# A change to a kernel

A Trainium2 kernel in raw Bass. Each change is traced through the code before it is run; then its result is given, and at the end why.

## The inputs

From the reference program:

~~~python
D_MODEL = 1024
BATCH = 1
SEQ = 512
DEPTH = 1
CHUNK = 64
SB_BLOCK = 128
SB_HEADS = 8
SB_HEAD_DIM = 64
SB_WIDTH = SB_HEADS * SB_HEAD_DIM
RET_HEADS = 8
RET_QK_DIM = 64
RET_V_DIM = 128
RET_QK_WIDTH = RET_HEADS * RET_QK_DIM
RET_V_WIDTH = RET_HEADS * RET_V_DIM
IN_COLS = 3 * SB_WIDTH + 2 * RET_QK_WIDTH + 2 * RET_V_WIDTH
N_BRANCHES = 2
ROPE_BASE = 10000.0
N_GROUPS = 4
EXPERTS_PER_GROUP = 4
N_EXPERTS = N_GROUPS * EXPERTS_PER_GROUP
TOP_K_IN_GROUP = 2
D_FF_EXPERT = 512
EPS = 1e-6
HEAD_DIM = 64
MIX_WIDTH = D_MODEL
N_HEADS_A = (MIX_WIDTH // 2) // HEAD_DIM
N_HEADS_B = (MIX_WIDTH // 2) // HEAD_DIM
D_NOPE = HEAD_DIM
D_ROPE = HEAD_DIM // 2
KV_RANK = 2 * HEAD_DIM
V_DIM = HEAD_DIM
IDX_HEADS = 8
IDX_DIM = HEAD_DIM
TOPK_MAX = 256
Q_BLOCK = 128
DILATED_PATTERNS = ((128, 1), (512, 4), (2048, 16))
CROSS_HEADS = 4
CROSS_HEAD_DIM = D_MODEL // CROSS_HEADS
MEM_TOKENS = 256
D_FF = 4 * D_MODEL
ROPE_THETA = 10000.0
NORM_EPS = 1e-6
_drawn_inputs = setup_inputs
def setup_inputs(seed=0):
    out = dict(first_inputs(seed))
    for name, value in second_inputs(seed + 1).items():
        if name != "x":
            out[name + "_2"] = value
    return out
def setup_inputs(seed=0):
    import zlib
    import numpy as np
    out = dict(_drawn_inputs(seed))
    spreads = {}
    factors = {'b_gate': 3.686,
     'ret_norm_g': 3.066,
     'b_group_router': 3.861,
     'b_expert_router': 4.508,
     'norm_mix_g_2': 3.004,
     'kv_norm_g_2': 8.0,
     'norm_cross_g_2': 8.0,
     'norm_mem_g_2': 8.0,
     'norm_mlp_g_2': 9.664,
     'norm_final_g_2': 7.425}
    for name, (base, spread) in spreads.items():
        noise = np.random.default_rng([zlib.crc32(name.encode()), seed]).standard_normal(out[name].shape)
        drawn = base * np.exp(spread * noise) if base else spread * noise
        out[name] = __import__('jax').numpy.asarray(drawn.astype(out[name].dtype))
    for name, factor in factors.items():
        out[name] = (out[name] * factor).astype(out[name].dtype)
    return out
~~~

## The kernel

This version passes the check below. Parts that the changes do not touch are left out, as marked.

~~~python
import numpy as np
import concourse.bass as bass
from concourse import mybir
F32 = mybir.dt.float32
FR = mybir.dt.float32r
I32 = mybir.dt.int32
U32 = mybir.dt.uint32
ACT = mybir.ActivationFunctionType
ALU = mybir.AluOpType
AX = mybir.AxisListType
P = 128
D = 1024
S = 512
KT = D // P
TB = S // P
HEADS = 8
HD = 64
RV = 128
NG, NE = 4, 16
NR = NG + NE
FF = 512
MEM = 256
CH_HEADS, CH_DIM = 4, 256
# ... lines 24 to 34 left out
SEG = {512: 0, 384: 512, 128: 896, 256: 1024}
SPAN = 1280
# ... lines 37 to 43 left out
LAYERS = [("sb_q", 2), ("sb_k", 2), ("sb_v", 2), ("ret_v", 4), ("ret_q", 2), ("ret_k", 2),
          ("gate_sb", 4), ("sb_out", 2), ("ret_g", 4), ("gate_ret", 4), ("ret_out", 4), ("out", 4),
# ... lines 46 to 59 left out
def build(nc, d):
    BASE = 16512
    def at(name, kb, shape, dt=F32):
        return nc.alloc_sbuf_tensor_at(name, shape, dt, offset=BASE + int(kb * 1024))
    def sem(name):
        return nc.alloc_semaphore(name)
# ... lines 66 to 77 left out
    before = at("before", 130, [P, P])
# ... lines 79 to 93 left out
    def load_chunk(sp, c, i=0):
# ... lines 95 to 123 left out
    def dense_sync(sp, name, after=None):
# ... lines 125 to 132 left out
    def dense_pool(pool, name, after=None, halves_first=False):
# ... lines 134 to 221 left out
    class Norm:
        def __init__(self, tag, x, gain, temps_kb, n_tok=S, hi=None, lo=None, out=None, bank=0,
# ... lines 224 to 230 left out
            if sums:
                self.sq = [at(f"{tag}_sq{b}", kb, [P, n_tok])
                           for b, kb in enumerate((temps_kb, temps_kb + w) + more_sq)]
# ... lines 234 to 329 left out
    def link(dve, ins):
        steps["dve"] += 1
        ins.then_inc(dve_step, 1)
# ... lines 333 to 376 left out
    tri_r, minus_r, ident_r, hide_r = (at(n, 140 + i / 2, [P, P], FR)
                                       for i, n in enumerate(("neg_tri_r", "neg_ones_r", "ident_r", "hide_r")))
# ... lines 379 to 503 left out
    Z = [flat[:, 1536 * b:1536 * b + SPAN] for b in range(2)]
# ... lines 505 to 519 left out
    def sticks_tensor(pe):
# ... lines 521 to 532 left out
        def scores(h):
# ... lines 534 to 536 left out
            for j in range(TB):
                o, n = span(j)
                pe.matmul(Z[h % 2][:, o:o + n], sb_k[r:r + HD, h // 2, j * P:(j + 1) * P],
                          sb_q[r:r + HD, h // 2, j * P:S], start=(j != 3), stop=False, skip_group_check=True)
            for j in range(TB):
                o, n = span(j)
                mm = pe.matmul(Z[h % 2][:, o:o + P], ident_r[:, :], hide_r[:, :], start=False, stop=True,
                               skip_group_check=True)
            mm.then_inc(z_done, 1)
        def logs(h):
            for part, ready in ((l_hi, l_high), (l_lo, l_low)):
                pe.wait_ge(ready, h + 1)
                for j in range(TB):
                    o, n = span(j)
                    mm = pe.matmul(Z[h % 2][:, o:o + n], tri_r[:, :], part[:, o:o + n],
                                   start=False, stop=True, skip_group_check=True)
                for j in range(TB):
                    o, n = span(j)
                    for j2 in range(j + 1, TB):
                        o2, n2 = span(j2)
                        mm = pe.matmul(Z[h % 2][:, o + n - n2:o + n], minus_r[:, :], part[:, o2:o2 + n2],
# ... lines 558 to 586 left out
    def sticks_vector(dve):
# ... lines 588 to 590 left out
        def size(h):
# ... lines 592 to 594 left out
            dve.tensor_scalar(za[h % 2][:, :].bitcast(I32), Z[h % 2].bitcast(I32), 0x7fffffff, None, ALU.bitwise_and)               .then_inc(z_abs, 1)
        def softplus(h):
            dve.wait_ge(z_ln, h + 1)
            dve.scalar_tensor_tensor(out=za[h % 2][:, :], in0=Z[h % 2], scalar=0.0, in1=za[h % 2][:, :],
# ... lines 599 to 629 left out
    def sticks_scalar(act):
# ... lines 631 to 638 left out
        def weights(h):
# ... lines 640 to 642 left out
            act.activation(zw[h % 2][:, :], Z[h % 2], ACT.Exp).then_inc(w_done, 1)
        def high(p):
            act.wait_ge(y_done, p + 1)
            act.activation(y_hi[:, p, :], psum[:, 6, :], ACT.Copy).then_inc(y_high, 1)
        act.preload_act_table_set("natural_log_exp_and_others")
        log1p(0)
        logs_high(0)
        split_at = {min(h for h in range(HEADS) if UPTO_V[h] >= 4 * (b + 1)): b for b in range(4)}
        for h in range(HEADS):
            if h + 1 < HEADS:
                log1p(h + 1)
            if h >= 2 and h % 2 == 0:
                high(h // 2 - 1)
            weights(h)
            if h + 1 < HEADS:
                logs_high(h + 1)
            if h in split_at:
                split_hi(act, V_C + 2 + split_at[h], V_T + 4 * (split_at[h] + 1))
        high(HEADS // 2 - 1)
    gate = at("gate", 160, [P, KT, S])
    mix = gate
    ret_q = at("ret_q", 144, [P, 4, S])
    ret_k = at("ret_k", 152, [P, 4, S])
    rotated, moved = sem("rotated"), [sem(f"rotated_moved{b}") for b in range(2)]
    rot_counts = {"rotated": 0, "moved": [0, 0]}
    class Rotary:
        def __init__(self, tag, temps_kb, layers):
            self.t = [[at(f"{tag}_t{b}{n}", temps_kb[b] + 2 * n, [P, S]) for n in range(4)] for b in range(2)]
            self.first, self.added, self.free, n = {}, [], [], rot_counts
            for name, pairs, moves in layers:
                self.first[name] = len(self.added)
                for _ in range(pairs):
                    b = len(self.added) % 2
                    n["rotated"] += 2
                    self.added.append(n["rotated"])
                    n["moved"][b] += 16 * moves
                    self.free.append((moved[b], n["moved"][b]) if moves else (rotated, self.added[-1]))
        def wait(self, eng, name, q):
            u = self.first[name] + q
            for v in (u - 1, u):
                eng.wait_ge(*self.free[v])
        def vector(self, dve, name, pairs, first=0, cos=cos64, sin=sin64):
            dve.wait_ge(bank_free, FIRST_TILE[name] + 2 * first + 4)
            for q in range(first, first + pairs):
                u = self.first[name] + q
                t = self.t[u % 2]
                t0 = FIRST_TILE[name] + 2 * q
                a, b = psum[:, t0 % 4, :], psum[:, (t0 + 1) % 4, :]
                dve.wait_ge(tile_done, t0 + 2)
                if u >= 2:
                    dve.wait_ge(*self.free[u - 2])
                dve.tensor_tensor(t[0][:, :], a, cos[:, :], ALU.mult)
                dve.tensor_tensor(t[3][:, :], a, sin[:, :], ALU.mult).then_inc(bank_free, 1)
                dve.tensor_tensor(t[1][:, :], b, sin[:, :], ALU.mult)
                dve.tensor_tensor(t[2][:, :], b, cos[:, :], ALU.mult).then_inc(bank_free, 1)
        def pool(self, pool, name, q):
            t = self.t[(self.first[name] + q) % 2]
            pool.wait_ge(bank_free, FIRST_TILE[name] + 2 * q + 2 + 4)
            pool.tensor_tensor(t[0][:, :], t[0][:, :], t[1][:, :], ALU.subtract).then_inc(rotated, 1)
            pool.tensor_tensor(t[2][:, :], t[2][:, :], t[3][:, :], ALU.add).then_inc(rotated, 1)
        def move_narrow(self, sp, name, out):
            u = self.first[name]
            sp.wait_ge(rotated, self.added[u])
            for h in range(HEADS):
                for half in range(2):
                    r = HD * (1 - h % 2) + 16 * half
                    sp.dma_start(out[r:r + 16, h, :], self.t[u % 2][2 * half][16 * h:16 * h + 16, :])\
                      .then_inc(moved[u % 2], 16)
        def move(self, sp, name, out, q, heads=4):
            u = self.first[name] + q
            sp.wait_ge(rotated, self.added[u])
            for h in range(heads):
                for half in range(2):
                    r = HD * (h % 2) + 32 * half
                    sp.dma_start(out[r:r + 32, 2 * q + h // 2, :], self.t[u % 2][2 * half][32 * h:32 * h + 32, :])\
                      .then_inc(moved[u % 2], 16)
    rot1 = Rotary("rot1", (88, 104), [("ret_q", 2, 8), ("ret_k", 2, 8)])
    names3 = ("ret_v", "ret_q", "ret_k", "gate_sb", "sb_out")
    def gate_sync(sp):
        for name in names3:
            to = {"ret_q": ret_q, "ret_k": ret_k}.get(name)
# ... lines 724 to 729 stand in the diff
    def gate_scalar(act):
        for name in ("ret_q", "ret_k"):
            dense_act(act, name)
        dense_act(act, "gate_sb", lambda e, i, j, bank: e.activation(
            gate[:, bass.ds(4 * i + j, 1), :], psum[:, bank:bank + 1, :], ACT.Sigmoid,
            bias=cols[:, bass.ds(4 * i + j + COLS["bgate"], 1)]).then_inc(bank_free, 1))
        dense_act(act, "sb_out")
    def gate_vector(dve):
        def gated(e, i, j, bank):
            e.wait_ge(tile_done, FIRST_TILE["sb_out"] + j + 1)
            e.tensor_tensor(mix[:, j, :], psum[:, bank, :], gate[:, j, :], ALU.mult).then_inc(bank_free, 1)
        rot1.vector(dve, "ret_q", 2)
        rot1.vector(dve, "ret_k", 2)
        dve.wait_ge(bank_free, FIRST_TILE["sb_out"] + 4)
        dense_vector(dve, "sb_out", gated)
    def gate_tensor(pe):
        dense_pe(pe, "ret_q", x_hi, x_lo)
        dense_pe(pe, "ret_k", x_hi, x_lo)
# ... lines 748 to 758 stand in the diff
    HEADS_NORMED_LATE = 4
    def retention_first_decays(sp):
# ... lines 761 to 770 stand in the diff
        def scores(p):
            if p >= 1:
                pe.wait_ge(rp_done, 2 * p)
            for j in range(TB):
                o, n = span(j)
                for h in (2 * p, 2 * p + 1):
                    r = HD * (h % 2)
                    mm = pe.matmul(Z[h % 2][:, o:o + n], ret_k[r:r + HD, p, j * P:(j + 1) * P],
                                   ret_q[r:r + HD, p, j * P:S], start=(j != 3), stop=True, skip_group_check=True)
            mm.then_inc(rs_done, 1)
        def values(h):
            pe.wait_ge(rp_done, h + 1)
            if h >= 2:
                pe.wait_ge(rr_done, h - 1)
            for j in range(TB):
                o, n = span(j)
                mm = pe.matmul(psum[:, 6 + h % 2, S - n:S], ret_v[:, j, h * RV:(h + 1) * RV],
                               prod[h % 3][:, o:o + n], start=(j == 0), stop=(j == TB - 1), skip_group_check=True)
            mm.then_inc(rv_done, 1)
        def mean_square(h):
            pe.wait_ge(rsq_done, h + 1)
            pe.matmul(psum[:, 6 + h % 2, :], ones[:, :], ret_sq[h % 2][:, :], start=True, stop=True)\
              .then_inc(rm_done, 1)
        scores(0)
        for h in range(HEADS):
            values(h)
            if h % 2 == 0 and h + 2 < HEADS:
                scores(h // 2 + 1)
            if h >= 1:
                mean_square(h - 1)
        mean_square(HEADS - 1)
    def retention_norm(dve, h):
        dve.wait_ge(rr_done, h + 1)
        dve.reciprocal(ret_rms[h][:, :], ret_rms[h][:, :]).then_inc(ri_done, 1)
        dve.wait_ge(ri_done, h + 1)
        dve.scalar_tensor_tensor(out=ret_y[:, h, :], in0=ret_y[:, h, :], scalar=col("ret", h),
                                 in1=ret_rms[h][:, :], op0=ALU.mult, op1=ALU.mult).then_inc(ry_done, 1)
# ... lines 808 to 819 stand in the diff
        decayed(4)
        decayed(5)
        retention_norm(dve, 0)
        decayed(6)
        decayed(7)
        for h in range(1, HEADS - HEADS_NORMED_LATE):
            retention_norm(dve, h)
    def retention_scalar(act):
        for h in range(HEADS + 1):
            if h < HEADS:
                act.wait_ge(rv_done, h + 1)
                act.activation(ret_y[:, h, :], psum[:, 6 + h % 2, :], ACT.Copy).then_inc(rc_done, 1)
                if h >= 2:
                    act.wait_ge(rm_done, h - 1)
                act.activation(ret_sq[h % 2][:, :], psum[:, 6 + h % 2, :], ACT.Square).then_inc(rsq_done, 1)
            if h >= 1:
                act.wait_ge(rm_done, h)
                act.activation(ret_rms[h - 1][:, :], psum[:, 6 + (h - 1) % 2, :], ACT.Sqrt, scale=1.0 / RV,
                               bias=col("eps")).then_inc(rr_done, 1)
    g_tmp = [at(f"g_tmp{b}", 144 + 2 * b, [P, S]) for b in range(4)]
    gate2 = at("gate2", 190, [P, KT, S])
    m_tmp = [at(f"m_tmp{b}", 152 + 2 * b, [P, S]) for b in range(4)]
    g_mul, g_hi, g_lo, m_add, m_hi, m_lo = (
        sem("mix_" + n) for n in ("gated", "gated_high", "gated_low", "sum", "high", "low"))
    mem = at("mem", 176, [P, KT, MEM])
    mem_landed = sem("mem_landed")
    m_high = at("mem_hi", 88, [P, KT, MEM], FR)
    m_low = at("mem_lo", 104, [P, KT, MEM], FR)
    m_rows = [nc.dram_tensor(f"mem_rows_{n}", [P, KT, MEM], F32).ap() for n in ("hi", "lo")]
    m_stored = sem("mem_rows_stored")
    norm_mem = Norm("norm_mem", mem, "mem", 184, n_tok=MEM, hi=m_high, lo=m_low, bank=7, rstd_kb=140, y_kb=141)
    norm2 = Norm("norm2", res, "ffn", 184, deferred=True)
    hn = at("hn", 144, [P, KT, S])
    hn_ready = sem("hn_ready")
    names5 = ("ret_g", "gate_ret", "ret_out", "out")
    def mix_sync(sp):
        sp.wait_ge(rv_done, HEADS)
        sp.dma_start(mem[:, :, :], d["mem"]).then_inc(mem_landed, 16)
        for name in names5[:-1]:
            dense_sync(sp, name)
        sp.wait_ge(m_lo, KT)
        for t, n in ((w_router[:, :, :], "w_router"), (b_router[:, :], "b_router"), (ranks[:, :], "ranks"),
                     (firsts[:, :], "firsts"), (dest[:, :], "dest"), (list_rows[:, :], "empty")):
            sp.dma_start(t, d[n]).then_inc(r_in, 16)
        dense_sync(sp, "out")
        norm_mem.wait_split(sp)
        sp.dma_start(m_rows[0], m_high[:, :, :].bitcast(F32)).then_inc(m_stored, 16)
        sp.dma_start(m_rows[1], m_low[:, :, :].bitcast(F32)).then_inc(m_stored, 16)
    def mix_gpsimd(pool):
        for name in names5:
            dense_pool(pool, name)
    def mix_scalar(act):
        t0, c0 = FIRST_TILE["ret_g"], FIRST_CHUNK["ret_g"]
        def high(t):
            act.wait_ge(g_mul, t + 1)
            act.activation(y_hi[:, t, :], g_tmp[t % 4][:, :], ACT.Copy).then_inc(g_hi, 1)
        act.wait_ge(bank_free, t0 + 4)
        for t in range(KT):
            act.wait_ge(tile_done, t0 + t + 1)
            if t >= 4:
                act.wait_ge(g_lo, t - 3)
            act.activation(g_tmp[t % 4][:, :], psum[:, (t0 + t) % 4, :], ACT.Silu).then_inc(bank_free, 1)
            if t % 2 == 1:
                split_hi(act, c0 + 2 + t // 2, t0 + t + 1)
            if t >= 1:
                high(t - 1)
        high(KT - 1)
        norm_mem.act_sum(act, lambda e, kt: e.wait_ge(mem_landed, 16), root=False)
        dense_act(act, "gate_ret", lambda e, i, j, bank: e.activation(
            gate2[:, bass.ds(4 * i + j, 1), :], psum[:, bank:bank + 1, :], ACT.Sigmoid,
            bias=cols[:, bass.ds(4 * i + j + COLS["bgate"] + KT, 1)]).then_inc(bank_free, 1))
        norm_mem.act_root(act)
        t0, c0 = FIRST_TILE["ret_out"], FIRST_CHUNK["ret_out"]
        for t in range(KT):
            act.wait_ge(m_add, t + 1)
            act.activation(x_hi[:, t, :], mix[:, t, :], ACT.Copy).then_inc(m_hi, 1)
            if t % 2 == 1:
                split_hi(act, c0 + 2 + t // 2, t0 + t + 1)
        norm_mem.act_split(act)
        residual_act(act, "out", norm2, root=False, gained=lambda t: act.activation(
# ... lines 900 to 954 left out
    def small(name, shape, dt=F32):
        t = at("r_" + name, _small[0], shape, dt)
        _small[0] += (int(np.prod(shape[1:])) * 4 + 31) // 32 * 32 / 1024
# ... lines 958 to 1152 left out
    def route_vector(dve):
# ... lines 1154 to 1164 left out
        for q in range(TB):
            ins = dve.scalar_tensor_tensor(out=lg[:, q, :], in0=psum[:, 6, q * NR:(q + 1) * NR],
                                           scalar=tok_rstd[:, q:q + 1], in1=b_router[:, :], op0=ALU.mult, op1=ALU.add)
        link(dve, ins)
# ... lines 1169 to 1176 left out
        for q in range(TB):
            ins = dve.tensor_tensor(ml4[:, q], ml4[:, q], wide(gpen[:, q, :], [P, NG, 4], 2), ALU.add)
        link(dve, ins)
# ... lines 1180 to 1190 left out
        for k in range(2):
            ins = dve.tensor_tensor(pick[:, k], psum[:, 6, 0:TB * NE].rearrange("p (q e) -> p q e", e=NE),
                                    eoh[:, k], ALU.mult)
        link(dve, ins)
        for k in range(2):
            ins = dve.tensor_reduce(rank[:, k, :], pick[:, k], AX.X, ALU.add)
        link(dve, ins)
# ... lines 1198 to 1209 left out
        for v in range(TB):
            ins = dve.tensor_tensor(list_hot[:, :, v, :], tagged[:, :, :, :].rearrange("p k q e -> p (k q) e"),
                                    wide(in_window[:, :, v], [P, 2 * TB, NE], 2), ALU.mult)
        ins.then_inc(hot_done, 1)
# ... lines 1214 to 1260 left out
    vm_hi, vm_lo = (at(f"v_mem_in_{n}", 16 + 8 * i, [P, KT, MEM], FR) for i, n in enumerate(("hi", "lo")))
    vc_out = [at(f"v_mem{m}", kb, [P, D]) for m, kb in enumerate((140, 92))]
# ... lines 1263 to 1455 left out
    yrow = [[at(f"yrow{k}{q}", kb + 4 * q, [P, D]) for q in range(TB)] for k, kb in enumerate((32, 160))]
# ... lines 1457 to 1462 left out
    r12_inv, esum = (at(f"end_{n}", 88 + 2 * i, [P, S]) for i, n in enumerate(("rms12", "mean")))
# ... lines 1464 to 1613 left out
    relu = [at(f"relu{b}", kb, [P, S]) for b, kb in enumerate((183, 197))]
    KV_SUMMED, KV_ROOTED, KV_INVERTED, KV_NORMED = 1, 2, 3, 4
    kv_sq, kv_rms, kv_rstd = (at(f"kv_{n}", 183 + 2 * i, [P, S]) for i, n in enumerate(("sq", "rms", "rstd")))
# ... lines 1617 to 1687 left out
    def project_scalar(act):
# ... lines 1689 to 1701 left out
        for q in range(TB):
            ins = act.activation(w_eff[:, q, :], psum[:, 5, q * HEADS:(q + 1) * HEADS], ACT.Copy,
                                 scale=tok_r12[:, q:q + 1])
        ins.then_inc(wi_ready, 1)
# ... lines 1706 to 1718 left out
        for src, r, odd in ((k_both, HD, 0), (k_r, 0, 1)):
            for h in range(odd, HEADS, 2):
                ins = act.activation(k_a[r:r + 32, h, :], src[r:r + 32, :], ACT.Copy)
        ins.then_inc(ql_read, 1)
# ... lines 1723 to 1727 left out
    def project_vector(dve):
        dve.wait_ge(proj_in, 80)
        dve.wait_ge(r12_done, 1)
        for table in (cos_k, sin_k):
            ins = dve.tensor_tensor(table[:, :], table[:, :], r12[:, :], ALU.mult)
        link(dve, ins)
# ... lines 1734 to 1765 left out
        for u, (qt, h, o, n) in enumerate(INDEX):
# ... lines 1767 to 1796 left out
    def project_tensor(pe):
# ... lines 1798 to 1819 left out
        rot2.wait(pe, "q_idx", 1)
# ... lines 1821 to 1824 left out
        for u, (qt, h, o, n) in enumerate(INDEX):
# ... lines 1826 to 1846 left out
    smax, snmax, ssum, sinv = ([at(f"{n}{b}", 78 + (3 * i + b) / 32, [P, TB]) for b in range(3)]
                               for i, n in enumerate(("smax", "snmax", "ssum", "sinv")))
# ... lines 1849 to 1861 left out
    def attend_tensor(pe):
# ... lines 1863 to 1915 left out
        rot2.wait(pe, "k_b", 1)
# ... lines 1917 to 1927 left out
    def attend_vector(dve):
# ... lines 1929 to 1932 left out
        def softmax(h, part):
# ... lines 1934 to 1947 left out
            for qt in blocks:
                n = P * (qt + 1)
                ins = dve.tensor_reduce(smax[b][:, qt:qt + 1], score[b][:, SEG[n]:SEG[n] + n], AX.X, ALU.max)
            link(dve, ins)
# ... lines 1952 to 1973 left out
    def attend_scalar(act):
# ... lines 1975 to 1977 left out
        def exp(h, part):
# ... lines 1979 to 1981 left out
            for qt in ((3,), (2, 1, 0))[part]:
                n = P * (qt + 1)
                ins = act.activation(score[b][:, SEG[n]:SEG[n] + n], score[b][:, SEG[n]:SEG[n] + n], ACT.Exp,
                                     bias=snmax[b][:, qt:qt + 1], scale=scale, accum_out=ssum[b][:, qt:qt + 1])
            if part:
                ins.then_inc(s_exp, 1)
        def copy_t(h):
            if h >= 3:
                act.wait_ge(av_done, COUNTED + (h - 3) // 2 + 1)
            for part, (lo, hi) in enumerate(((0, S), (S, SPAN))):
# ... lines 1992 to 2011 left out
    def attend_gpsimd(pool):
        for h in range(A_HEADS):
            b = h % 3
            pool.wait_ge(s_inv, COUNTED + h + 1)
            for qt in (2, 1, 0):
                n, o = P * (qt + 1), SEG[P * (qt + 1)]
                ins = pool.tensor_scalar(score[b][:, o:o + n], score[b][:, o:o + n], sinv[b][:, qt:qt + 1], None, ALU.mult)
            ins.then_inc(s_norm_pool, 1)
# ... lines 2020 to 2026 left out
    cmx, cnm, csm, cin = ([at(f"{n}{b}", 192 + (4 * i + b) / 32, [P, TB]) for b in range(2)]
                          for i, n in enumerate(("cmax", "cnmax", "csum", "cinv")))
    cv_low = sem("cross_values_low")
    cs_done, cs_max, cs_exp, cs_norm, ct_done2, ct_read2, cv_done, cv_high = (
        rp_done, rv_done, rc_done, rsq_done, rm_done, rr_done, ri_done, ry_done)
# ... lines 2032 to 2043 left out
    def cross_stage_scalar(act):
        residual_act(act, "out2", norm_cross, root=False, gained=lambda t: norm_cross.high_gained(act, t))
        def exp(h):
            act.wait_ge(cs_max, COUNTED + h + 1)
            for q in range(TB):
                ins = act.activation(cs[h % 2][:, q, :], cross_z[h % 2][:, 256 * q:256 * (q + 1)], ACT.Exp, bias=cnm[h % 2][:, q:q + 1], scale=CH_DIM ** -0.5,
                                     accum_out=csm[h % 2][:, q:q + 1])
            ins.then_inc(cs_exp, 1)
        dense_act(act, "q_cross", hooks={0: lambda: norm_cross.act_root(act), 1: lambda: exp(0), 2: lambda: exp(1)})
        def copy_t(h):
# ... lines 2054 to 2056 left out
            for m in range(MEM // P):
                ins = act.activation(ct[h % 2][:, m, :], psum[:, m, :], ACT.Copy)
            ins.then_inc(ct_read2, 1)
# ... lines 2060 to 2306 left out
def _layout(v):
# ... lines 2308 to 2318 left out
    parts = {
        "sb_q": w_in[:, o[0]:o[1]], "sb_k": w_in[:, o[1]:o[2]], "sb_v": w_in[:, o[2]:o[3]],
        "gate_sb": wg[:, :D], "sb_out": a["w_sb_out"][0],
        "ret_q": w_in[:, o[3] + rh], "ret_k": w_in[:, o[4] + rh], "ret_v": w_in[:, o[5]:o[6]],
# ... lines 2323 to 2364 left out
    decay = np.exp(log_gamma[:, None, None] * dist) * seen * HD ** -0.5
# ... lines 2366 to 2376 left out
    return {
# ... lines 2378 to 2391 left out
        "decay": decay.astype(f32), "dil_bias": dil_bias.astype(f32), "causal": causal.astype(f32),
# ... lines 2393 to 2410 left out
~~~

## The check

Each version is built for the chip and then run in the instruction-level simulator with its race detector on. The run must end, and the outputs must be finite and agree with the reference within bounds. A version can fail by a data race, a semaphore race, a deadlock, NaN or inf, wrong values, a read of memory that it has not written, or a refusal by the build. The simulator fills memory that was never written with NaN and refuses most reads of bytes that still belong to an earlier tile.

## Change 1, to the kernel above

~~~diff
--- before.py
+++ after.py
@@ -724,6 +724,8 @@
             dense_sync(sp, name, after=to and (lambda b: rot1.move(sp, name, to, b)))
             if name == "ret_v":
                 retention_first_decays(sp)
+            if name == "gate_sb":
+                retention_more_decays(sp)
     def gate_gpsimd(pool):
         for name in names3:
             dense_pool(pool, name, after=(lambda e, i, b: rot1.pool(e, name, b)) if name in rot1.first else None)
@@ -748,11 +750,13 @@
         dense_pe(pe, "gate_sb", x_hi, x_lo)
         dense_pe(pe, "sb_out", y_hi, y_lo, kts=4, norm=Parts(y_low))
     prod = [at(f"ret_prod{b}", kb, [P, SPAN]) for b, kb in enumerate((176, 181, 139))]
-    dec = [at(f"decay{b}", 186 + 2 * b, [P, S]) for b in range(2)]
+    dec = [at(f"decay{b}", kb, [P, S]) for b, kb in enumerate((186, 188, 110, 108))]
+    DECAY_AT = (0, 1, 2, 3, 0, 1, 2, 0)
+    DECAY_NTH = (1, 1, 1, 1, 2, 2, 2, 3)
     ret_y = at("ret_y", 80, [P, KT, S])
     ret_sq = [at(f"ret_sq{b}", 134.5 + 2 * b, [P, S]) for b in range(2)]
     ret_rms = [at(f"ret_rms{h}", 96 + 2 * h, [P, S]) for h in range(HEADS)]
-    r_landed = [sem(f"decay_landed{b}") for b in range(2)]
+    r_landed = [sem(f"decay_landed{b}") for b in range(4)]
     rs_done, rp_done, rv_done, rc_done, rsq_done, rm_done, rr_done, ri_done, ry_done = (
         sem("ret_" + n) for n in ("scores", "decayed", "values", "copied", "squared", "summed", "rooted", "inverted",
                                   "normed"))
@@ -761,10 +765,14 @@
         sp.wait_ge(y_done, HEADS // 2)
         for h in range(2):
             sp.dma_start(dec[h][:, :], d["decay"][h]).then_inc(r_landed[h], 16)
+    def retention_more_decays(sp):
+        rot1.wait(sp, "ret_k", 1)
+        for h in range(2, 4):
+            sp.dma_start(dec[h][:, :], d["decay"][h]).then_inc(r_landed[h], 16)
     def retention_sync(sp):
-        for h in range(2, HEADS):
-            sp.wait_ge(rp_done, h - 1)
-            sp.dma_start(dec[h % 2][:, :], d["decay"][h]).then_inc(r_landed[h % 2], 16)
+        for h, b in ((4, 0), (5, 1), (6, 2), (7, 0)):
+            sp.wait_ge(rp_done, 5 if h == 7 else h - 3)
+            sp.dma_start(dec[b][:, :], d["decay"][h]).then_inc(r_landed[b], 16)
     def retention_tensor(pe):
         rot1.wait(pe, "ret_k", 1)
         pe.wait_ge(bank_free, FIRST_TILE["ret_g"] + 4)
@@ -808,12 +816,12 @@
     def retention_vector(dve):
         def decayed(h):
             dve.wait_ge(rs_done, h // 2 + 1)
-            dve.wait_ge(r_landed[h % 2], 16 * (h // 2 + 1))
+            dve.wait_ge(r_landed[DECAY_AT[h]], 16 * DECAY_NTH[h])
             if h >= 3:
                 dve.wait_ge(rv_done, h - 2)
             for j in range(TB):
                 o, n = span(j)
-                ins = dve.tensor_tensor(prod[h % 3][:, o:o + n], Z[h % 2][:, o:o + n], dec[h % 2][:, 0:n], ALU.mult)
+                ins = dve.tensor_tensor(prod[h % 3][:, o:o + n], Z[h % 2][:, o:o + n], dec[DECAY_AT[h]][:, 0:n], ALU.mult)
             ins.then_inc(rp_done, 1)
         for h in range(4):
             decayed(h)
~~~

### Trace

1. Diff inventory.
 - `gate_sync`: a call `retention_more_decays(sp)` after the `gate_sb` chunks and before `sb_out`.
 - `dec`: two tiles at 186 and 188 become four, adding 110 and 108 KiB, 2 KiB each. `DECAY_AT` and `DECAY_NTH` are new tables.
 - `r_landed`: two semaphores become four.
 - `retention_more_decays`: waits on `rot1.wait(sp, "ret_k", 1)`, then loads heads 2 and 3 into `dec[2]` and `dec[3]`.
 - `retention_sync`: loads only heads 4 to 7, into slots 0, 1, 2, 0, with new `rp_done` thresholds.
 - `decayed`: its wait and its operand are indexed through the tables.

2. Addresses. A [128, 512] fp32 tile takes 2 KiB per partition, so `dec[2]` is 110..112 and `dec[3]` is 108..110. `rot1` has `temps_kb` (88, 104), so its `t[1]` tiles start at 104, 106, 108 and 110: `dec[3]` lies on `t[1][2]` and `dec[2]` on `t[1][3]`. `ret_rms[h]` starts at `96 + 2 * h`: `dec[3]` is also `ret_rms[6]`, and `dec[2]` is `ret_rms[7]`. `m_low` covers 104..112 as well. `ret_y` (80..96), `prod` (176..181, 181..186, 139..144) and `ret_q`/`ret_k` (144..160) do not touch the new bytes.

3. Can the first loads of heads 2 and 3 overtake the rotary use? Units: ret_q gives u=0,1; ret_k gives u=2,3. The constructor gives `moved[0]` 128 then 256 and `moved[1]` 128 then 256. `wait(sp, "ret_k", 1)` has u=3 and waits on `free[2]` = (moved[0], 256) and `free[3]` = (moved[1], 256). Each move set is 4 heads × 2 halves × 16 = 128, so 256 is the full total and every move out of `t[1]` has finished.

4. `t[1][3]` is never moved by DMA; its last reader is Pool's `t[2] + t[3]`. That instruction increments `rotated`, and `move` has `sp.wait_ge(rotated, self.added[u])` with added = 8 for u=3, before its DMAs. The Vector writes of `t` precede Pool through `bank_free`. The completed moves therefore stand behind every rotary access to 108..112.

5. Does SP block on something that only SP can supply later? The ret_k moves are passed as `after=` to `dense_sync` for ret_k; the lambda reads the loop's `name` and `to`, so it only makes sense called within that iteration, before gate_sb. The body of `dense_sync` is left out. The moves depend on ret_k chunks, which SP has loaded by then. Gate_sb chunks are also issued before the new wait, and the loads of the later `dense_sync` for sb_out are merely delayed. No printed producer of `moved` or `rotated` waits on sb_out, so this wait can be met.

6. The tables by hand, with loads per slot. Slot 0: heads 0, 4, 7, waits 16, 32, 48. Slot 1: heads 1, 5, waits 16, 32. Slot 2: heads 2, 6, waits 16, 32. Slot 3: head 3, wait 16. `DECAY_AT` (0,1,2,3,0,1,2,0) and `DECAY_NTH` (1,1,1,1,2,2,2,3) give exactly these values.

7. Could two loads of one slot be in flight, so that a count of 32 is met by mixed increments? The Trainium skill's page on DMA says two DMAs in flight sharing a semaphore can satisfy a wait before the earlier one has landed. Head 4 waits for `rp_done` 1, meaning `decayed(0)` ended, which itself waited for slot 0's 16. Head 5 needs 2, after slot 1's 16. Head 6 needs 3, after slot 2's 16. Head 7 needs 5, and `decayed(4)` waited for slot 0's 32. Each slot has one load at a time.

8. The same thresholds protect the old data: slot 0 is overwritten by head 4 after `decayed(0)` and by head 7 after `decayed(4)`; slots 1 and 2 after `decayed(1)` and `decayed(2)`. `rp_done` sits on the last of four multiplies of one in-order Vector queue. Head 7 written with the general form `h - 3` would give 4, too early for `decayed(4)`; the explicit 5 avoids this.

9. Does SP's order stall Vector? `decayed(4)` needs head 4, released at rp 1; `decayed(5)` and `decayed(6)` need releases at 2 and 3; `decayed(7)` needs release at 5. `retention_norm(dve, 0)` between them needs `rr_done` 1, reached through `values(0)`, `values(1)` and `mean_square(0)`, none of which needs decay 6 or 7. SP's sequence 1, 2, 3, 5 is increasing, so it runs through to `rv_done` 8.

10. The overlap with `ret_rms`. ScalarE writes `ret_rms[6]` after `rm_done` 7. That comes from `mean_square(6)`, which waited `rsq_done` 7; that square waited `rv_done` 7; `values(6)` waited `rp_done` 7. Thus `decayed(3)`, the only reader of `dec[3]`, is done. `ret_rms[7]` needs `rm_done` 8, reached only after `rp_done` 8, so `decayed(6)` and its load are done. Lower `ret_rms` tiles end at 108.

11. `m_low` shares 104..112. Its writer is left out, but `ret_rms[4..7]` already hold those bytes later than any decay access, so an ordering after their reads covers `dec` too. Other tenants of 108..112 between the rotary and the norms cannot be seen in the omitted lines.

12. Legality: `tensor_tensor` still multiplies a PSUM `Z` by an SBUF tile at partition 0, one PSUM input, width n ≤ 512. The DMAs keep their shapes. Two more semaphores are allocated against the 256 on the core, of which some are reserved; the total and any later reuse of `r_landed` are left out.

13. Weighing. The riskiest new access is the DMA into `dec[3]`/`dec[2]` over live rotary temporaries; `rot1.wait(sp, "ret_k", 1)` closes it, and the `rp_done`→`rv_done`→`rsq_done`→`rm_done` chain closes the later `ret_rms` overwrite. The remaining doubt is in unseen semaphore totals and unseen tenants. The forecast is a pass.

Verdict before the run: it passes the check (chance of passing: 88 in 100).

### Result

The version passed the check. It also gave the right result on a Trainium2 chip.

## Why change 1 passed

A near version deadlocked:

~~~text
DeadlockException: Deadlock detected!
simulate(): machine quiescent with 16 timeline(s) still parked — deadlock:
  core 0 I-11809: parked on SemWait { wait: SyncWait { sync_type: semaphore, id: 103, ant_name: Some("lo_ready"), wait_mode: sem_ge_reg, wait_value: None, wait_reg: Some("PE_tmp_6950") }, receive_overhead_ns: 12 }
  core 0 I-1296: parked on SemWait { wait: SyncWait { sync_type: semaphore, id: 105, ant_name: Some("bank_free"), wait_mode: sem_ge_imm, wait_value: Some(42), wait_reg: None }, receive_overhead_ns: 35 }
[cut]
~~~

From that version to this one:

~~~diff
--- before.py
+++ after.py
@@ -725,4 +725,6 @@
             if name == "ret_v":
                 retention_first_decays(sp)
+            if name == "gate_sb":
+                retention_more_decays(sp)
     def gate_gpsimd(pool):
         for name in names3:
@@ -764,4 +766,5 @@
         for h in range(2):
             sp.dma_start(dec[h][:, :], d["decay"][h]).then_inc(r_landed[h], 16)
+    def retention_more_decays(sp):
         rot1.wait(sp, "ret_k", 1)
         for h in range(2, 4):
~~~

The easiest place to break is the point on SP's queue where it waits before loading heads 2 and 3. `dec[3]` (108 KiB) and `dec[2]` (110 KiB) lie on rotary temporaries `t[1][2]` and `t[1][3]`, so their loads stand behind `rot1.wait(sp, "ret_k", 1)`, which holds until both `moved` semaphores reach 256. SP itself issues the DMAs that supply those increments, in `rot1.move` for ret_q and ret_k.

The rule, from the code, is that a queue must not wait for increments that only its own later instructions start. Here `retention_more_decays(sp)` is called under `if name == "gate_sb"`, after ret_q and ret_k in `names3`.

In the near version the same wait stood in `retention_first_decays`, called after ret_v, so the moves and later chunk loads were behind it. The message fits: one instruction is parked on `lo_ready` and I-1296 on `bank_free` 42, likely engines starved of the weights and the moves that SP had still to start. SP's own parked line is not among those printed.

Once loaded, the slots are safe: head 4 waits for `rp_done` 1, head 5 for 2, head 6 for 3 and head 7 for 5. `ret_rms[6]` and `ret_rms[7]` are written only after `rm_done` 7 and 8, which follow the last uses of `dec[3]` and `dec[2]`.

The trace in hindsight. Step 5 decided it: it asked whether SP waits for something only SP can supply later, the fault of the near version. Steps 3 and 4 show that the wait covers the reused bytes. Recounted, 256 per `moved` semaphore, `rotated` 8, the slot counts 16, 32, 48 and the `ret_rms` chain all agree with the code. Step 5 rested on the left-out body of `dense_sync` for when the moves are issued, and step 11 on left-out tenants and the unseen writer of `m_low`. The clean simulator run settles those for the checker, and the build settles step 12's semaphore total; the correct chip run is separate evidence.

To carry over. When a load is moved earlier on a queue to reuse temporaries, check that its wait stands after every instruction on that same queue that starts the awaited increments, as well as that the wait covers the last access to the bytes.
